# Layer A: the v-tile moves go from the scalar queue to the sync queue, interleaved with an unrolled weight-load sequence

A Trainium2 kernel in raw Bass, reviewed for correctness before it was run.

## The reference

~~~python
import jax, jax.numpy as jnp
from jax import lax
import numpy as np
D_MODEL = 1024
BATCH = 1
SEQ = 512
DEPTH = 4
N_MIXERS = 3
N_A_LAYERS = (DEPTH + 2) // 3
N_B_LAYERS = (DEPTH + 1) // 3
N_C_LAYERS = DEPTH // 3
NORM_EPS = 1e-6
NEG_BIG = -1e30
LB_FLOOR = 1e-30
A_WIDTH = D_MODEL
A_HEAD_DIM = 128
A_HEADS = A_WIDTH // A_HEAD_DIM
A_CHUNK = 64
B_HEAD_DIM = 64
B_HEADS = D_MODEL // B_HEAD_DIM
B_WIDTH = B_HEADS * B_HEAD_DIM
DILATED_GROUPS = ((128, 1), (512, 4), (2048, 16))
B_N_GROUPS = len(DILATED_GROUPS)
ALIBI_MAX_EXP = 8.0
C_WIDTH = D_MODEL
C_CHUNK = 128
C_GROUPS = 8
C_GROUP_DIM = C_WIDTH // C_GROUPS
kernel_name = 'hybrid_hgrn2_dilated_gmlp'
def rms_norm(x, w):
    xf = x.astype(jnp.float32)
    y = xf * lax.rsqrt(jnp.mean(xf * xf, axis=-1, keepdims=True) + NORM_EPS)
    return (y * w.astype(jnp.float32)).astype(x.dtype)
def layer_norm(x, w, b):
    xf = x.astype(jnp.float32)
    mu = jnp.mean(xf, axis=-1, keepdims=True)
    xc = xf - mu
    y = xc * lax.rsqrt(jnp.mean(xc * xc, axis=-1, keepdims=True) + NORM_EPS)
    return (y * w.astype(jnp.float32) + b.astype(jnp.float32)).astype(x.dtype)
def hgrn2_mixer(h, w_in, lower_bound, o_norm_w, w_out):
    bsz, seq, _ = h.shape
    n_chunks = seq // A_CHUNK
    q, f, inp_v, g = jnp.split(h @ w_in, 4, axis=-1)
    f32 = jnp.float32
    q = jax.nn.silu(q.astype(f32))
    f = f.astype(f32)
    lb = lower_bound.astype(f32)
    k = (1.0 - lb) * jax.nn.sigmoid(-f)
    log_f = jnp.logaddexp(jnp.log(jnp.maximum(lb, LB_FLOOR)),
                          jnp.log1p(-lb) + jax.nn.log_sigmoid(f))
    def heads(t):
        return t.reshape(bsz, n_chunks, A_CHUNK, A_HEADS, A_HEAD_DIM).transpose(1, 0, 3, 2, 4)
    xs = (heads(q), heads(k), heads(inp_v.astype(f32)), heads(log_f))
    causal = jnp.tril(jnp.ones((A_CHUNK, A_CHUNK), dtype=bool))
    def chunk_step(state, inp):
        qc, kc, vc, lc = inp
        b = jnp.cumsum(lc, axis=-2)
        diff = b[..., :, None, :] - b[..., None, :, :]
        decay = jnp.exp(jnp.where(causal[:, :, None], diff, NEG_BIG))
        scores = jnp.einsum('bhtk,bhsk,bhtsk->bhts', qc, kc, decay)
        o = scores @ vc + jnp.einsum('bhtk,bhkv->bhtv', qc * jnp.exp(b), state)
        b_last = b[..., -1:, :]
        state = (jnp.exp(b_last[..., 0, :])[..., None] * state
                 + jnp.einsum('bhsk,bhsv->bhkv', kc * jnp.exp(b_last - b), vc))
        return state, o
    state0 = jnp.zeros((bsz, A_HEADS, A_HEAD_DIM, A_HEAD_DIM), f32)
    _, o = lax.scan(chunk_step, state0, xs)
    o = o.transpose(1, 0, 3, 2, 4).reshape(bsz, seq, A_HEADS, A_HEAD_DIM)
    o = rms_norm(o, o_norm_w).reshape(bsz, seq, A_WIDTH)
    y = (o * jax.nn.silu(g.astype(f32))).astype(h.dtype)
    return y @ w_out
def dilated_window_attention(q, k, v, window, dilation, slopes):
    bsz, nh, seq, hd = q.shape
    n_keys = window // dilation
    sub_len = seq // dilation
    n_blk = -(-sub_len // n_keys)
    pad = n_blk * n_keys - sub_len
    def to_blocks(t):
        t = t.reshape(bsz, nh, sub_len, dilation, hd).transpose(0, 1, 3, 2, 4)
        t = jnp.pad(t, ((0, 0), (0, 0), (0, 0), (0, pad), (0, 0)))
        return t.reshape(bsz, nh, dilation, n_blk, n_keys, hd)
    def with_prev(t):
        prev = jnp.pad(t, ((0, 0), (0, 0), (0, 0), (1, 0), (0, 0), (0, 0)))[:, :, :, :-1]
        return jnp.concatenate([prev, t], axis=-2)
    qb = to_blocks(q)
    kb = with_prev(to_blocks(k))
    vb = with_prev(to_blocks(v))
    scores = jnp.einsum('bhrnid,bhrnjd->bhrnij', qb, kb).astype(jnp.float32) * (hd ** -0.5)
    qi = jnp.arange(n_keys)[:, None]
    kj = jnp.arange(2 * n_keys)[None, :]
    dist = n_keys + qi - kj
    key_idx = (jnp.arange(n_blk)[:, None, None] - 1) * n_keys + kj
    valid = (dist >= 0) & (dist <= n_keys) & (key_idx >= 0)
    alibi = -slopes.astype(jnp.float32)[:, None, None, None, None] * (dist * dilation).astype(jnp.float32)
    scores = jnp.where(valid, scores + alibi, NEG_BIG)
    lse = jax.nn.logsumexp(scores, axis=-1)
    p = jnp.exp(scores - lse[..., None])
    o = jnp.einsum('bhrnij,bhrnjd->bhrnid', p.astype(v.dtype), vb)
    o = o.reshape(bsz, nh, dilation, n_blk * n_keys, hd)[:, :, :, :sub_len]
    o = o.transpose(0, 1, 3, 2, 4).reshape(bsz, nh, seq, hd)
    lse = lse.reshape(bsz, nh, dilation, n_blk * n_keys)[..., :sub_len]
    lse = lse.transpose(0, 1, 3, 2).reshape(bsz, nh, seq)
    return o, lse
def dilated_attention_mixer(h, w_in, q_norm_w, k_norm_w, w_out):
    bsz, seq, _ = h.shape
    proj = h @ w_in
    n_qkv = 3 * B_N_GROUPS * B_WIDTH
    qkv = proj[..., :n_qkv].reshape(bsz, seq, B_N_GROUPS, 3, B_HEADS, B_HEAD_DIM)
    g = proj[..., n_qkv:]
    n_total = B_N_GROUPS * B_HEADS
    slopes = jnp.exp2(-ALIBI_MAX_EXP * jnp.arange(1, n_total + 1, dtype=jnp.float32) / n_total)
    slopes = slopes.reshape(B_N_GROUPS, B_HEADS)
    outs, lses = [], []
    for gi, (window, dilation) in enumerate(DILATED_GROUPS):
        q = rms_norm(qkv[:, :, gi, 0], q_norm_w[gi]).transpose(0, 2, 1, 3)
        k = rms_norm(qkv[:, :, gi, 1], k_norm_w[gi]).transpose(0, 2, 1, 3)
        v = qkv[:, :, gi, 2].transpose(0, 2, 1, 3)
        o, lse = dilated_window_attention(q, k, v, window, dilation, slopes[gi])
        outs.append(o)
        lses.append(lse)
    weights = jax.nn.softmax(jnp.stack(lses), axis=0)
    o = jnp.einsum('gbhs,gbhsd->bshd', weights.astype(outs[0].dtype), jnp.stack(outs))
    o = o.reshape(bsz, seq, B_WIDTH)
    y = (o.astype(jnp.float32) * jax.nn.silu(g.astype(jnp.float32))).astype(h.dtype)
    return y @ w_out
def spatial_gating_mixer(h, w_in, v_norm_w, v_norm_b, w_s, b_s, w_out):
    bsz, seq, _ = h.shape
    u, v, g = jnp.split(h @ w_in, 3, axis=-1)
    u = jax.nn.gelu(u)
    v = layer_norm(jax.nn.gelu(v), v_norm_w, v_norm_b)
    v = v.reshape(bsz, seq // C_CHUNK, C_CHUNK, C_GROUPS, C_GROUP_DIM)
    w_causal = w_s * jnp.tril(jnp.ones((C_CHUNK, C_CHUNK), dtype=w_s.dtype))
    s = jnp.einsum('gts,bnsgc->bntgc', w_causal, v) + b_s.T[None, None, :, :, None]
    y = u * s.reshape(bsz, seq, C_WIDTH) * jax.nn.silu(g)
    return y @ w_out
def setup_inputs(seed: int = 0) -> dict:
    key = jax.random.key(seed)
    ks = jax.random.split(key, 16)
    nrm = jax.random.normal
    f32 = jnp.float32
    return {
        'x': nrm(ks[0], (BATCH, SEQ, D_MODEL), f32),
        'norm_w': 1.0 + 0.02 * nrm(ks[1], (DEPTH, D_MODEL), f32),
        'a_w_in': nrm(ks[2], (N_A_LAYERS, D_MODEL, 4 * A_WIDTH), f32) * D_MODEL ** -0.5,
        'a_lower_bounds': 0.1 * nrm(ks[3], (N_A_LAYERS, A_WIDTH), f32),
        'a_o_norm_w': 1.0 + 0.02 * nrm(ks[4], (N_A_LAYERS, A_HEAD_DIM), f32),
        'a_w_out': nrm(ks[5], (N_A_LAYERS, A_WIDTH, D_MODEL), f32) * A_WIDTH ** -0.5,
        'b_w_in': nrm(ks[6], (N_B_LAYERS, D_MODEL, (3 * B_N_GROUPS + 1) * B_WIDTH), f32) * D_MODEL ** -0.5,
        'b_q_norm_w': 1.0 + 0.02 * nrm(ks[7], (N_B_LAYERS, B_N_GROUPS, B_HEAD_DIM), f32),
        'b_k_norm_w': 1.0 + 0.02 * nrm(ks[8], (N_B_LAYERS, B_N_GROUPS, B_HEAD_DIM), f32),
        'b_w_out': nrm(ks[9], (N_B_LAYERS, B_WIDTH, D_MODEL), f32) * B_WIDTH ** -0.5,
        'c_w_in': nrm(ks[10], (N_C_LAYERS, D_MODEL, 3 * C_WIDTH), f32) * D_MODEL ** -0.5,
        'c_v_norm_w': 1.0 + 0.02 * nrm(ks[11], (N_C_LAYERS, C_WIDTH), f32),
        'c_v_norm_b': 0.02 * nrm(ks[12], (N_C_LAYERS, C_WIDTH), f32),
        'c_w_s': nrm(ks[13], (N_C_LAYERS, C_GROUPS, C_CHUNK, C_CHUNK), f32) * C_CHUNK ** -0.5,
        'c_b_s': 1.0 + 0.1 * nrm(ks[14], (N_C_LAYERS, C_GROUPS, C_CHUNK), f32),
        'c_w_out': nrm(ks[15], (N_C_LAYERS, C_WIDTH, D_MODEL), f32) * C_WIDTH ** -0.5,
    }
def reference(x, norm_w, a_w_in, a_lower_bounds, a_o_norm_w, a_w_out,
              b_w_in, b_q_norm_w, b_k_norm_w, b_w_out,
              c_w_in, c_v_norm_w, c_v_norm_b, c_w_s, c_b_s, c_w_out):
    lb_soft = jax.nn.softmax(a_lower_bounds.astype(jnp.float32), axis=0)
    lower_bounds = jnp.cumsum(lb_soft, axis=0) - lb_soft[0]
    for layer in range(DEPTH):
        h = rms_norm(x, norm_w[layer])
        kind, idx = layer % N_MIXERS, layer // N_MIXERS
        if kind == 0:
            y = hgrn2_mixer(h, a_w_in[idx], lower_bounds[idx], a_o_norm_w[idx], a_w_out[idx])
        elif kind == 1:
            y = dilated_attention_mixer(h, b_w_in[idx], b_q_norm_w[idx], b_k_norm_w[idx], b_w_out[idx])
        else:
            y = spatial_gating_mixer(h, c_w_in[idx], c_v_norm_w[idx], c_v_norm_b[idx],
                                     c_w_s[idx], c_b_s[idx], c_w_out[idx])
        x = x + y.astype(x.dtype)
    return x
_drawn_inputs = setup_inputs
def setup_inputs(seed=0):
    import zlib
    import numpy as np
    out = dict(_drawn_inputs(seed))
    spreads = {}
    factors = {'a_lower_bounds': 8.0,
     'a_o_norm_w': 3.845,
     'b_q_norm_w': 8.0,
     'b_k_norm_w': 8.0,
     'c_v_norm_w': 8.0,
     'c_v_norm_b': 8.0}
    for name, (base, spread) in spreads.items():
        noise = np.random.default_rng([zlib.crc32(name.encode()), seed]).standard_normal(out[name].shape)
        drawn = base * np.exp(spread * noise) if base else spread * noise
        out[name] = __import__('jax').numpy.asarray(drawn.astype(out[name].dtype))
    for name, factor in factors.items():
        out[name] = (out[name] * factor).astype(out[name].dtype)
    return out
~~~

## The kernel before

This version passed the check below.

Parts that the change does not touch are left out, as marked.

~~~python
from contextlib import ExitStack
import numpy as np
import concourse.bass as bass
from concourse import mybir
F32 = mybir.dt.float32
F32R = mybir.dt.float32r
U8 = mybir.dt.uint8
ALU = mybir.AluOpType
ACT = mybir.ActivationFunctionType
AX = mybir.AxisListType.X
P = 128
D = 1024
S = 512
KT = D // P
TT = S // P
HEADS = D // P
EPS = 1e-6
LB_FLOOR = 1e-30
RAW = 4
HALF = 4
SLOTS = 2 * HALF
A_PARTS = (1, 0, 2, 3)
B_PARTS = (0, 1, 3, 4, 2, 5, 8, 6, 7, 9)
B_RING = (0, 1, 4, 5, 2, 6, 7, 4, 5, 3)
A_CHUNKS, B_CHUNKS, OUT_CHUNKS = len(A_PARTS), len(B_PARTS), 8
OUT_RING = (0, 1, 4, 5, 2, 3, 6, 7)
WIDE = 4
OUT_UNITS = 2 * WIDE
FINAL = tuple(WIDE + 1 + t for t in range(TT))
LOWER, UPPER = 0, 2
C_V_CHUNKS, C_UG_CHUNKS = 8, 16
LEVELS = 7
QUADS = (2, 8, 32)
WINDOW = 32
WINDOWS = P // WINDOW
VISIT_ENDS = (WINDOWS, 2 * WINDOWS, 3 * WINDOWS, 4 * WINDOWS)
BLOCKS_OF = (((0, 0), (1, 0)), ((2, 0), (3, 0)), ((0, 1), (1, 1), (2, 1)), ((3, 1), (0, 2), (1, 2), (2, 2), (3, 2)))
BLOCK_ORDER = ((0, 0), (1, 0), (2, 0), (3, 0), (2, 1), (3, 1), (3, 2), (0, 1), (1, 1), (2, 2), (3, 3), (3, 4))
G_STEPS = VISIT_ENDS[-1]
KEPT = 2 + 3 * (len(QUADS) - 1)
MOVES = 5
SPREAD = 2
QUAD_MASK = 3 * WINDOW // 2
QUAD_AT = ((1, 0), (0, 192), (1, 192))
MASKS = WINDOW + WINDOW // 2 + QUAD_MASK * (len(QUADS) - 1)
SCRATCH = 15664
SMALL_CONSTANTS = 10
GELU_SCALE = 2 * (2 / np.pi) ** 0.5
MASKED = -3e38
DIL = (1, 4, 16)
V_MOVES = 16 * 16
B_UNITS = 8
B_BANKS = B_UNITS + 2
V0_BANK, GATE_BANK = 4, 9
UNIT_BANK = (0, 1, 2, 3, 5, 6, 7, 8)
B_TURNS = 7
QK_TURNS = (0, 1, 2, 3, 5, 6, 7)
B_SLOTS = 4
SCORES_AT = (4, 26)
BIAS_AT = (4.5, 9.0, 26.5, 26.7)
EXPS_AT = (8.5, 16.5, 30, 36)
NORMAL_AT = (10.4, 18, 34, 44.1)
TURN_AT = (15, 23, 40, 49)
VALUES_AT = (26, 53)
LAYER_IN = (HEADS * A_CHUNKS, HEADS * B_CHUNKS, C_V_CHUNKS + C_UG_CHUNKS, HEADS * A_CHUNKS)
IN0 = [sum(LAYER_IN[:n]) + OUT_CHUNKS * n for n in range(4)]
OUT0 = [IN0[n] + LAYER_IN[n] for n in range(4)]
ACC_OF = (HEADS * A_CHUNKS, HEADS * B_BANKS, 2 * TT + C_UG_CHUNKS, HEADS * A_CHUNKS)
# ... lines 69 to 84 left out
def shape_constants():
# ... lines 86 to 105 left out
    slopes = np.tile(np.exp2(-8.0 * n / 48).astype(np.float32), (P, 1))
# ... lines 107 to 109 left out
def build(nc, x, norm_w, a_w_in, a_lower_bounds, a_o_norm_w, a_w_out, b_w_in, b_q_norm_w, b_k_norm_w,
# ... lines 111 to 113 left out
    def sb(name, shape, dt=F32):
        return ctx.enter_context(nc.sbuf_tensor(name, shape, dt))
    def sem(name):
        return ctx.enter_context(nc.semaphore(name))
    with ctx:
# ... lines 119 to 135 left out
        with nc.sbuf_tensor("e_op", [P, 2, TT, KT, P], F32R) as e_op:
# ... lines 137 to 211 left out
        ps = [ctx.enter_context(nc.psum_tensor(f"ps{n}", [P, S], F32)) for n in (0, 1)]
        scores2 = ctx.enter_context(nc.psum_tensor("scores2", [P, 2 * S], F32))
        ps += [scores2[:, 0:S], scores2[:, S:2 * S]]
        ps += [ctx.enter_context(nc.psum_tensor(f"ps{n}", [P, S], F32)) for n in range(4, 8)]
# ... lines 216 to 279 left out
        rs_done = sem("rs_done")
        o_ready = sem("o_ready")
        sq_done = sem("sq_done")
        oms_done = sem("oms_done")
# ... lines 284 to 341 left out
        def landed(n0, per, j, par, c):
            n = n0 + per * par + c
            return n % RAW, 16 * (n // RAW + 1) + 16 * (2 * per // RAW) * j
        def chunk(n0, per, j, par, c):
            return n0 + per * par + c + 2 * per * j
# ... lines 347 to 384 left out
        def by_residue(bank):
            return bank[:].rearrange("p (r a) -> p r a", r=DIL[1])
        def tile_token(tokens):
            return tokens.rearrange("p (t a r) -> p t r a", t=TT, r=DIL[1])
        def tile_residue(tokens):
            return tokens.rearrange("p (r t a) -> p t r a", t=TT, r=DIL[1])
        def by_tile(bank):
            return bank[:].rearrange("p (t r a) -> p t r a", t=TT, r=DIL[1])
        def wide_bank(n, t):
            return acc[t] if t < 2 else ((obank, spare) if n == 2 else score)[t - 2]
        def v_bank(u):
            return (acc[0], acc[1], score[0], score[1])[u % 4][:]
        @block.sync
        def _(sp):
            def load(slot, src, n):
                if static(n):
                    if n >= RAW:
                        sp.wait_ge(lo_done, n - (RAW - 1))
                    sp.dma_start(raw[:, slot], src).then_inc(raw_landed[slot], 16)
                else:
                    split = sp.to_reg(n - (RAW - 1))
                    sp.dma_start(raw[:, slot], src).wait_op(lo_done, split, "sem-ge").then_inc(raw_landed[slot], 16)
            def load_columns(n0, w, cols):
                for c, col in enumerate(cols):
                    load((n0 + c) % RAW, columns(w, col), n0 + c)
            def load_first(n, chunks):
                for c in chunks:
                    w, col = ((a_w_in[n // 3], A_PARTS[c] * D) if n % 3 == 0 else
                              (b_w_in[0], B_PARTS[c] * D) if n == 1 else (c_w_in[0], D + c * P))
                    load((IN0[n] + c) % RAW, columns(w, col), IN0[n] + c)
            def load_layer(n, w, parts):
                per = len(parts)
                def body(j, par, proj, mix, end):
                    if proj:
                        for c, part in enumerate(parts):
                            if static(j) and j == 0 and par == 0 and c < (RAW if n else 2):
                                continue
                            col = j * (2 * P) + (part * D + par * P)
                            if not static(col):
                                col = sp.snap(col)
                            load(landed(IN0[n], per, j, par, c)[0], columns(w, col), chunk(IN0[n], per, j, par, c))
                iterations(body)
            sp.dma_start(norm_row, norm_w[0:1, :]).then_inc(s_nrow, 16)
            for t in range(TT):
                sp.dma_start(xt[:, t], x[0, t * P:(t + 1) * P, :]).then_inc(s_x[t], 16)
                if t in (1, 2):
                    load(t - 1, columns(a_w_in[0], A_PARTS[t - 1] * D), t - 1)
            for n in range(layers):
                w_out = (a_w_out, b_w_out, c_w_out, a_w_out)[n][n // 3]
                if n:
                    load_first(n, (0, 1))
                    sp.wait_ge(y_lo, KT * n)
                    sp.dma_start(norm_b, norm_w[n:n + 1, :].to_broadcast([P, D])).then_inc(s_normw, 16)
                    load_first(n, (2, 3))
                if n % 3 == 0:
                    load_layer(n, a_w_in[n // 3], A_PARTS)
                if n == 1:
                    sp.wait_ge(y_done, KT)
                    sp.dma_start(b_dist, c_negdist).then_inc(s_dist, 16)
                    load_layer(n, b_w_in[0], B_PARTS)
                if n == 2:
                    sp.wait_ge(y_done, 2 * KT)
                    sp.dma_start(causal, c_causal).then_inc(s_cvec, 16)
                    sp.dma_start(c_ws, c_w_s[0].rearrange("g t s -> t g s")).then_inc(s_cvec, 16)
                    sp.dma_start(c_bs, c_b_s[0:1].to_broadcast([P, HEADS, P])).then_inc(s_cvec, 16)
                    load_columns(IN0[n] + RAW, c_w_in[0], [D + c * P for c in range(RAW, C_V_CHUNKS)])
                    load_columns(IN0[n] + C_V_CHUNKS, c_w_in[0],
                                 [part * D + g * P for g in range(HEADS) for part in (0, 2)])
                load_columns(OUT0[n], w_out, [c * P for c in range(OUT_CHUNKS)])
            pieces = [(t, slice(0, D), FINAL[t]) for t in range(TT - 1)]
            pieces += [(TT - 1, slice(0, 768), FINAL[-1]), (TT - 1, slice(768, D), FINAL[-1] + 1)]
            for t, cols, units in pieces:
                sp.wait_ge(x_new, (layers - 1) * OUT_UNITS + units)
                sp.dma_start(out[0, t * P:(t + 1) * P, cols], xt[:, t, cols]).then_inc(s_out, 16)
            sp.wait_ge(s_out, 16 * len(pieces))
        @block.gpsimd
        def _(pool):
            pool.dma_start(ident[:], c_ident).then_inc(s_ident, 16)
            pool.dma_start(vec_rows[0:16, :], a_lower_bounds.rearrange("l (h p) -> (l h) p", p=P)).then_inc(s_const, 16)
            pool.dma_start(vec_rows[16:18, :], a_o_norm_w).then_inc(s_const, 16)
            pool.dma_start(vec_rows[24:32, :], c_v_norm_w.rearrange("l (g p) -> (l g) p", p=P)).then_inc(s_const, 16)
            pool.dma_start(vec_rows[32:40, :], c_v_norm_b.rearrange("l (g p) -> (l g) p", p=P)).then_inc(s_const, 16)
            for e in range(2):
                pool.dma_start(vec_rows[18:21, e * 64:(e + 1) * 64], b_q_norm_w[0]).then_inc(s_const, 16)
                pool.dma_start(vec_rows[21:24, e * 64:(e + 1) * 64], b_k_norm_w[0]).then_inc(s_const, 16)
            pool.dma_start(perm[:], c_perm).then_inc(s_const, 16)
            pool.dma_start(slope[:], c_slopes).then_inc(s_const, 16)
            pool.dma_start(a_mask[:], c_masks).then_inc(s_mask, 16)
            def layer_a(idx):
                H0 = HEADS * idx
                def body(j, par, proj, mix, end):
                    head = j * 2 + par + H0
                    def move_keys(n, k):
                        m = 1 << n
                        nb = S // (2 * m)
                        k = k.rearrange("p (b u m) -> p b u m", u=2, m=m)[:, :, 0, :]
                        nc.gpsimd.tensor_tensor(k, k, totals(par, m, 2)[:, :, 1].unsqueeze(2).to_broadcast([P, nb, m]),
                                                ALU.mult).then_inc(keys_moved, 1)
                    def next_keys(r):
                        m = QUADS[r]
                        nb = S // (4 * m)
                        pool.wait_ge(keys_moved, head * LEVELS + 2 * r + 1)
                        k, to = (k_level(x, par).rearrange("p (b u m) -> p b u m", u=4, m=m) for x in (r, r + 1))
                        near = totals(par, m, 4).rearrange("p b (v u) -> p b v u", u=2)[:, :, :, 1]
# ... lines 489 to 494 left out
                        nc.gpsimd.tensor_tensor(to[:, :, 0], k[:, :, 0],
                                                near[:, :, 0].unsqueeze(2).to_broadcast([P, nb, m]),
                                                ALU.mult).then_inc(keys_moved, 1)
                        pool.wait_ge(keys_moved, head * LEVELS + 2 * r + 2)
                        nc.gpsimd.tensor_tensor(to[:, :, 0], to[:, :, 0], far, ALU.mult).then_inc(keys_moved, 1)
                    if proj:
                        pool.wait_ge(qk_done, head + 1)
                        move_keys(0, a_k[:, par])
                        next_keys(0)
                        if head:
                            pool.wait_ge(kT_ready, head)
                        next_keys(1)
                        pool.wait_ge(g_ready, head * G_STEPS + VISIT_ENDS[3])
                        for n in (5, 6):
                            pool.wait_ge(keys_moved, head * LEVELS + n)
                            move_keys(n, k_level(2, par))
                iterations(body)
# ... lines 512 to 515 left out
        def _(pe):
            def feature_step(bank, ring, k, tokens=slice(0, S)):
                w = (w_hi[:, ring, k, :], w_lo[:, ring, k, :])
                h = (op_hi[:, k, tokens], op_lo[:, k, tokens])
                for p, (a, b) in enumerate(terms(w, h)):
                    last = nc.tensor.matmul(bank, a, b, start=(k == 0 and p == 0), stop=(k == KT - 1 and p == 2))
                return last
            def token_step(bank, slots, k, t, tiled=False):
# ... lines 524 to 530 left out
                else:
                    h = (op_hi[:, k, t * P:(t + 1) * P], op_lo[:, k, t * P:(t + 1) * P])
                for p, (a, b) in enumerate(terms(h, w)):
                    last = nc.tensor.matmul(bank, a, b, start=(k == 0 and p == 0), stop=(k == KT - 1 and p == 2))
                return last
# ... lines 536 to 565 left out
            def wide(n, k, tiles):
                pe.wait_ge(y_lo, KT * n + k + 1)
                if k == 0:
                    pe.wait_ge(lo_done, OUT0[n] + 4)
                for t in tiles:
                    last = token_step(wide_bank(n, t)[:], LOWER, k, t)
                    if k == KT - 1:
                        last.then_inc(out_ready, 1)
            def output_projection(n):
                wide(n, KT - 1, range(TT))
                pe.wait_ge(lo_done, OUT0[n] + OUT_CHUNKS)
                for u, t in enumerate(range(TT), WIDE):
                    pe.wait_ge(x_new, OUT_UNITS * n + (u - WIDE + 1 if u < WIDE + 2 else u - 1))
                    if n == layers - 1 and t == TT - 1:
# ... lines 580 to 586 left out
            def last_unit(n, u, t):
                for part in range(2):
                    if part:
                        pe.wait_ge(x_new, OUT_UNITS * n + u)
                    slots = slice(UPPER + part * HALF, UPPER + part * HALF + 2)
                    for k in range(KT):
                        last = token_step(acc[(u + part) % 2][:, 0:256], slots, k, t)
                    last.then_inc(out_ready, 1)
            def lead_in(n):
                if n:
                    transpose_x(n, 2)
                for c in range(2):
                    if n % 3 == 0:
                        pe.wait_ge(h_lo, 8 * n + 4)
                        if n:
                            pe.wait_ge(x_new, OUT_UNITS * n - 1 + c)
                        pe.wait_ge(lo_done, IN0[n] + c + 1)
                        for k in range(KT):
                            if n == 0 and c == 1 and k == KT // 2:
# ... lines 606 to 617 left out
                if n % 3 == 0:
                    pe.wait_ge(h_lo, 8 * n + 8)
            def tile_unit(t, part):
                cols = slice(part * 256, part * 256 + 256)
                pe.wait_ge(lo_done, IN0[1] + 2 + 2 * part)
                if part == 0:
                    pe.wait_ge(h_lo, 8 + 2 * t + 2)
# ... lines 625 to 629 left out
            def v_unit(n, q, t):
                u = TT * q + t
                bank = v_bank(u)
                if q == 0:
                    pe.wait_ge(lo_done, IN0[n] + 4)
                    pe.wait_ge(h_lo, 8 * n + 2 * t + 2)
                if u < 2:
# ... lines 637 to 641 left out
                last.then_inc(acc_ready, 1)
            def layer_a(n, idx):
                H0 = HEADS * idx
                def body(j, par, proj, mix, end):
                    i = j * 2 + par
                    h = i + (H0 - 1)
# ... lines 648 to 699 left out
                    def states():
                        pe.wait_ge(kT_done, h + 1)
                        pe.wait_ge(v_landed, V_MOVES * (h + 1))
                        pe.wait_ge(sd_done, h * KEPT + KEPT)
                        for t in range(TT - 1):
# ... lines 705 to 707 left out
                    def values():
# ... lines 709 to 712 left out
                        for t in range(TT):
                            to = obank[:, t * P:(t + 1) * P]
                            last = nc.tensor.matmul(to, a_sd[:, t], a_vt[:, t], start=True, stop=(t == 0))
                            if t:
                                last = nc.tensor.matmul(to, a_q2[:, 0, t * P:(t + 1) * P], a_st[:, t - 1],
                                                        start=False, stop=True)
                        last.then_inc(o_ready, 1)
                    def turn_o():
                        pe.wait_ge(on_done, h)
# ... lines 722 to 726 left out
                    def bank_free(c):
                        first = static(i) and i == 0
                        if c == 0 and not first:
                            pe.wait_ge(v_act, i + H0)
                        if c == 1 and not first:
                            pe.wait_ge(gate_done, i + H0)
# ... lines 733 to 737 left out
                    def gate_bank(*ks):
                        for k in ks:
                            if k == 0:
                                pe.wait_ge(lo_done, chunk(IN0[n], len(A_PARTS), HEADS // 2 - 1, 1, 3) + 1)
                                pe.wait_ge(q_done, H0 + HEADS)
                            last = feature_step(acc[1][:], a_last_ring(1, 3), k)
# ... lines 744 to 747 left out
                    def first_tile(*ks):
                        for k in ks:
                            if k == 0:
                                pe.wait_ge(v_act, h + 1)
                            wide(n, k, (0,))
                    def third_tile(*ks):
# ... lines 754 to 808 left out
                    for ks in range(len(A_PARTS) * KT):
# ... lines 810 to 814 left out
                        elif proj and not (last_proj and c == 3):
                            if k == 0:
                                pe.wait_ge(lo_done, chunk(IN0[n], len(A_PARTS), j, par, c) + 1)
                                bank_free(c)
                            last = feature_step(acc[c % 2][:], a_ring(par, c), k)
# ... lines 820 to 824 left out
            def layer_b(n):
                def body(j, par, proj, mix, end):
                    i = j * 2 + par
                    h = i - 1
# ... lines 829 to 980 left out
                    for ks in range(begin, B_BANKS * KT):
                        v, k = divmod(ks, KT)
                        if proj:
                            bank = acc[v % 2]
                            if k == 0:
                                upto = {0: 3, V0_BANK: 4, V0_BANK + 1: 8, GATE_BANK: 9}
                                if v in upto:
                                    pe.wait_ge(lo_done, chunk(IN0[n], len(B_PARTS), j, par, upto[v]) + 1)
                                bank_free(v)
                            tiled = static(i) and i == 0 and v < TT
# ... lines 991 to 1007 left out
            def layer_c(n):
# ... lines 1009 to 1030 left out
                for q in range(2):
                    pe.wait_ge(lo_done, IN0[n] + 4 * q + 4)
                    for t in range(0 if q else 2, TT):
                        v_unit(n, q, t)
# ... lines 1035 to 1038 left out
                for p in range(C_V_CHUNKS // 2, LAYER_IN[n] // 2):
                    for c in range(2):
                        pe.wait_ge(lo_done, IN0[n] + 2 * p + c + 1)
                        if c == 0:
                            pe.wait_ge(gelu_done, 5 if p == 4 else 4 + p)
# ... lines 1044 to 1057 left out
            for n in range(layers):
                lead_in(n)
                if n % 3 == 0:
                    layer_a(n, n // 3)
                elif n == 1:
                    layer_b(n)
                else:
# ... lines 1065 to 1067 left out
        def _(act):
# ... lines 1069 to 1075 left out
            def split_pair(n0, p):
                for c in (2 * p, 2 * p + 1):
                    split_hi((n0 + c) % RAW, 16 * ((n0 + c) // RAW + 1), c_ring(c), None)
            def split_out(n, chunks):
                for c in chunks:
                    at = OUT0[n] + c
                    split_hi(at % RAW, 16 * (at // RAW + 1), OUT_RING[c], None)
            def split_first(n, chunks):
                for c in chunks:
                    at = IN0[n] + c
                    split_hi(at % RAW, 16 * (at // RAW + 1), first_ring(c), None)
            def square(n, t):
                if n == 0:
# ... lines 1089 to 1139 left out
                nc.scalar.activation(h_part(hi_bufs, n, t, half), turned_part(n, t, half),
                                     ACT.Copy).then_inc(h_hi, 1)
            def h_hi_parts(n, t):
                for half in range(2):
                    h_hi_part(n, t, half)
            def split_y(n, k):
                act.wait_ge(y_done, KT * n + k + 1)
                nc.scalar.activation(op_hi[:, k], y[:, k], ACT.Copy).then_inc(y_hi, 1)
            def output_chunks(n):
                split_out(n, (7,))
                if n + 1 < layers:
                    act.wait_ge(out_ready, OUT_UNITS * n + WIDE)
                    split_first(n + 1, (0, 1, 2, 3) if n == 1 else (0, 1))
            def layer_a(n, idx):
                H0, A0, per = HEADS * idx, ACC0[n], len(A_PARTS)
                def body(j, par, proj, mix, end):
                    i = j * 2 + par
                    h = i + (H0 - 1)
                    later = not static(h) or h > H0
                    def gate_sigmoid():
                        act.wait_ge(acc_ready, i * 4 + A0)
                        if not static(h) or h > 0:
                            act.wait_ge(gate_done, h)
                        nc.scalar.activation(a_sig[:, 1], acc[1][:], ACT.Sigmoid).then_inc(g_act, 1)
                    def freed_y(*ks):
                        for k in ks:
                            act.wait_ge(h_free, (KT - 1) * (2 * idx) + k + 1)
                            split_y(n, k)
                    if mix and proj:
                        gate_sigmoid()
                    def move_v():
                        act.wait_ge(v_act, i + H0 + 1)
                        if i + H0:
                            act.wait_ge(o_ready, i + H0)
                        for q in range(4):
                            rows = slice(q * WINDOW, (q + 1) * WINDOW)
                            for w in range(WINDOWS):
                                of = a_v[rows, par].rearrange("a (t w b) -> a w t b", t=TT, w=WINDOWS)[:, w]
                                nc.scalar.dma_start(a_vt[w * WINDOW:(w + 1) * WINDOW, :, rows], of).then_inc(v_landed, 16)
                    def k_out():
                        act.wait_ge(kT_ready, h + 1)
                        if later:
                            act.wait_ge(kv_ready, h)
                        nc.scalar.activation(a_kt, spare[:, 0:3 * P].rearrange("p (t c) -> p t c", t=3),
                                             ACT.Copy).then_inc(kT_done, 1)
                    def root(of):
                        act.wait_ge(oms_done, of + 1)
                        if not static(of) or of > 0:
                            act.wait_ge(rs_done, of)
                        nc.scalar.activation(a_ss[:, 1], a_ss[:, 0], ACT.Sqrt, scale=1.0 / P,
                                             bias=eps[:]).then_inc(oroot_done, 1)
                    def spread_windows():
                        act.wait_ge(sd_done, h * KEPT + KEPT)
                        for w in range(WINDOWS):
                            of = slice(w * WINDOW, (w + 1) * WINDOW)
                            last = nc.scalar.activation(a_sd[of, :, of], a_sw[of], ACT.Copy)
                        last.then_inc(sd_spread, 1)
                    def keep_blocks():
                        act.wait_ge(g_ready, h * G_STEPS + G_STEPS)
                        act.wait_ge(sd_done, h * KEPT + 5)
                        if later:
                            act.wait_ge(o_ready, h)
                        for group, tiles, w, at in ((0, slice(0, 2), 0, 0), (1, slice(2, 4), 0, 0), (2, slice(0, 3), 1, 0),
                                                    (3, slice(3, 4), 1, 0), (3, slice(0, 4), 2, 64)):
                            wide, count = (3 - w) * WINDOW, tiles.stop - tiles.start
                            at += QUAD_AT[-1][1]
                            of = score[1][group * WINDOW:(group + 1) * WINDOW, at:at + count * wide]
                            last = nc.scalar.activation(a_sd[w * WINDOW:(w + 1) * WINDOW, tiles, (w + 1) * WINDOW:],
                                                        of.rearrange("p (t c) -> p t c", t=count), ACT.Copy)
                        last.then_inc(sd_spread, 1)
                    last_proj = static(i) and i == HEADS - 1
                    if mix and not proj:
                        freed_y(0, 1, 2)
                        gate_sigmoid()
                        freed_y(3, 4, 5)
                        root(h - 1)
                        keep_blocks()
                        split_out(n, (4,))
                        spread_windows()
                    if proj:
                        if static(i) and i == 0:
                            if n:
# ... lines 1222 to 1224 left out
                        ring = a_last_ring if static(i) and i == HEADS - 1 else a_ring
                        split_chunks(IN0[n], per, j, par, (2, 3), ring)
                        act.wait_ge(acc_ready, i * 4 + (A0 + 1))
                        if not (static(i) and i < 2):
# ... lines 1229 to 1232 left out
                        nc.scalar.activation(a_sig[:, 2], acc[0][:], ACT.Sigmoid, scale=-1.0).then_inc(f_act, 1)
                        if last_proj:
                            split_out(n, (0,))
                        if mix:
                            keep_blocks()
                            spread_windows()
                        act.wait_ge(acc_ready, i * 4 + (A0 + 2))
                        if not (static(i) and i + H0 == 0):
                            act.wait_ge(q_done, i + H0)
                        nc.scalar.activation(a_sig[:, 0], acc[1][:], ACT.Sigmoid).then_inc(q_act, 1)
                        if last_proj:
                            split_out(n, (1,))
                        if mix:
                            k_out()
                        if not last_proj:
                            split_chunks(IN0[n], per, j if par == 0 else j + 1, 1 - par, (0, 1), a_ring)
                    if mix and not proj:
                        k_out()
                    if mix and not proj:
                        freed_y(6)
                        split_out(n, (5, 6))
                    if last_proj:
                        act.wait_ge(acc_ready, i * 4 + (A0 + 3))
                        split_out(n, (2,))
                    if last_proj:
                        split_out(n, (3,))
                    if mix:
                        act.wait_ge(o_ready, h + 1)
                        if not static(h) or h > 0:
                            act.wait_ge(oms_done, h)
                        nc.scalar.activation(a_sq, obank[:].rearrange("p (t c) -> p t c", t=TT),
                                             ACT.Square).then_inc(sq_done, 1)
                    if proj:
                        move_v()
                    if mix and not last_proj:
                        root(h)
                iterations(body)
            def layer_b(n):
                B0, per = ACC0[n], len(B_PARTS)
                def body(j, par, proj, mix, end):
                    i = j * 2 + par
                    h = i - 1
                    later = not static(h) or h > 0
                    prev = 1 - par
                    def qk_out(b, h=h, later=later):
                        act.wait_ge(qkT_ready, h * B_TURNS + (b + 1))
                        if later:
                            act.wait_ge(s_ready, h * 8)
                            if b < 2:
                                act.wait_ge(bo_ready, h * B_SLOTS)
                        g, part = divmod(b, 2)
                        col = 18 + 3 * part + g
                        of, to = turn[b % 2][:], b_qk[:, b]
                        if g < 2 and static(h) and h == 0:
                            of, to = by_tile(turn[b % 2]), (tile_token, tile_residue)[g](to)
                        elif g == 0:
                            of, to = by_residue(turn[b % 2]), by_token(to)
                        nc.scalar.activation(to, of, ACT.Copy, scale=vec[:, col:col + 1]).then_inc(qkT_done, 1)
                    def v_out():
                        act.wait_ge(qkT_ready, h * B_TURNS + B_TURNS)
                        if later:
                            act.wait_ge(bo_ready, h * B_SLOTS - 2)
                        nc.scalar.activation(b_v0, turn[0][:].rearrange("p (t c) -> p t c", t=TT),
                                             ACT.Copy).then_inc(qkT_done, 1)
                    def exps(w, units):
                        act.wait_ge(m_done, h * B_SLOTS + (w + 1))
# ... lines 1299 to 1306 left out
                    def p_out(w):
                        act.wait_ge(pT_ready, h * 8 + (2 * w + 1))
                        if w > 1 or w == 0 and later:
                            act.wait_ge(bo_ready, h * B_SLOTS + w - 1)
                        first = keys_from(w)
# ... lines 1312 to 1365 left out
                    def chunks(cs, free):
                        if free is not None:
                            act.wait_ge(acc_ready, i * B_BANKS + (B0 + free))
                        split_chunks(IN0[n], per, j, par, cs, b_ring)
                    def freed_y(k):
                        act.wait_ge(h_free, KT + k)
                        split_y(n, k)
                    if mix and not proj:
                        both = (0, 1)
                        qk_out(2)
# ... lines 1376 to 1399 left out
                    def next_chunk(c):
# ... lines 1401 to 1403 left out
                        else:
                            split_chunks(IN0[n], per, j if par == 0 else j + 1, 1 - par, (c,), b_ring)
                    plan = []
                    if proj:
                        if static(i) and i == 0:
                            for t in (2, 3):
# ... lines 1410 to 1516 left out
        def _(dve):
# ... lines 1518 to 1600 left out
            def bounds():
# ... lines 1602 to 1625 left out
                step(nc.vector.tensor_scalar(bound[:, 1], bound[:, 2], -1.0, 1.0, ALU.mult, ALU.add))
            def layer_a(n, idx):
                H0, A0 = HEADS * idx, ACC0[n]
                nc.vector.memset(a_ones, 1.0)
                nc.vector.memset(a_sw, 0.0)
                nc.vector.memset(a_sd, 0.0).then_inc(sd_zero, 1)
                dve.wait_ge(sd_zero, idx + 1)
                def body(j, par, proj, mix, end):
                    i = j * 2 + par
                    h = i + (H0 - 1)
# ... lines 1636 to 1669 left out
                    def turn_v():
                        dve.wait_ge(acc_ready, i * 4 + (A0 + 3))
                        if i + H0 > 1:
                            dve.wait_ge(v_landed, V_MOVES * (i + H0 - 1))
                        nc.vector.transpose(a_v[:, par], acc[0][:]).then_inc(v_act, 1)
                    def taken(g):
                        dve.wait_ge(g_ready, h * G_STEPS + VISIT_ENDS[g])
# ... lines 1677 to 1686 left out
                    def far_queries(r):
                        m = QUADS[r]
                        nb = S // (4 * m)
                        dve.wait_ge(queries_moved, head * MOVES + r + 1)
                        q, far = (q_level(r, par)[:, x].rearrange("p (b u m) -> p b u m", u=4, m=m) for x in range(2))
                        nc.vector.tensor_tensor(far[:, :, 1:3], q[:, :, 2:4],
                                                totals(par, m, 4)[:, :, 1:3].unsqueeze(3).to_broadcast([P, nb, 2, m]),
                                                ALU.mult).then_inc(far_done, 1)
                    def farthest_queries(r):
                        m = QUADS[r]
                        nb = S // (4 * m)
                        far = q_level(r, par)[:, 1].rearrange("p (b u m) -> p b u m", u=4, m=m)
                        dve.wait_ge(far_done, head * 6 + 2 * r + 1)
                        to = far[:, :, 3]
                        if m == WINDOW:
# ... lines 1702 to 1705 left out
                    def next_queries(r):
# ... lines 1707 to 1711 left out
                        if r == 1 and head:
                            dve.wait_ge(o_ready, head)
                        nc.vector.tensor_copy(to[:, :, 0], q[:, :, 0])
                        nc.vector.tensor_tensor(to[:, :, 1], q[:, :, 1], first.unsqueeze(2).to_broadcast([P, nb, m]), ALU.mult)
                        dve.wait_ge(far_done, head * 6 + 2 * r + 2)
                        nc.vector.tensor_tensor(to[:, :, 2:4], far[:, :, 1:4:2],
                                                first.unsqueeze(2).unsqueeze(3).to_broadcast([P, nb, 2, m]),
# ... lines 1719 to 1743 left out
                    def carry():
                        dve.wait_ge(kv_ready, h + 1)
                        if later:
                            dve.wait_ge(o_ready, h)
                        nc.vector.tensor_copy(a_st[:, 0], score[0][:, 0:P]).then_inc(st_step, 1)
                        for t in (1, 2):
# ... lines 1750 to 1866 left out
            def layer_b(n):
                B0 = ACC0[n]
                dve.wait_ge(s_dist, 16)
                def body(j, par, proj, mix, end):
                    i = j * 2 + par
                    h = i - 1
# ... lines 1873 to 2174 left out
_INPUTS = ("x", "norm_w", "a_w_in", "a_lower_bounds", "a_o_norm_w", "a_w_out", "b_w_in", "b_q_norm_w",
           "b_k_norm_w", "b_w_out", "c_w_in", "c_v_norm_w", "c_v_norm_b", "c_w_s", "c_b_s", "c_w_out")
def kernel(**inputs):
# ... lines 2178 to 2182 left out
    args = [nc.dram_tensor(name, a.shape, mybir.dt.from_np(a.dtype), kind="ExternalInput").ap()
            for name, a in arrays.items()]
    result = nc.dram_tensor("out_0", (1, S, D), F32, kind="ExternalOutput").ap()
# ... lines 2186 to 2189 left out
~~~

## The change

The sixteen small DMAs per head that carry the transposed v from `a_v` into `a_vt` leave the scalar engine, which is busy with activations and splits, and are issued by the sync engine instead. The sync engine's layer-A loads become one sequence over eight heads and the eight output-weight chunks. Each head's move is inserted at a fixed place in that sequence, behind the same `v_act` and `o_ready` waits as before. On the scalar engine the square root then follows the squares directly.

~~~diff
--- before.py
+++ after.py
@@ -411,8 +411,29 @@
                 for c in chunks:
                     w, col = ((a_w_in[n // 3], A_PARTS[c] * D) if n % 3 == 0 else
                               (b_w_in[0], B_PARTS[c] * D) if n == 1 else (c_w_in[0], D + c * P))
                     load((IN0[n] + c) % RAW, columns(w, col), IN0[n] + c)
+            def move_v(idx, i):
+                head = HEADS * idx + i
+                sp.wait_ge(v_act, head + 1)
+                if head:
+                    sp.wait_ge(o_ready, head)
+                for q in range(4):
+                    rows = slice(q * WINDOW, (q + 1) * WINDOW)
+                    for w in range(WINDOWS):
+                        of = a_v[rows, i % 2].rearrange("a (t w b) -> a w t b", t=TT, w=WINDOWS)[:, w]
+                        sp.dma_start(a_vt[w * WINDOW:(w + 1) * WINDOW, :, rows], of).then_inc(v_landed, 16)
+            def load_a(n, w, w_out):
+                idx = n // 3
+                for r in range(HEADS + 2):
+                    for c, part in enumerate(A_PARTS):
+                        if r >= HEADS:
+                            load_columns(OUT0[n] + (r - HEADS) * 4 + c, w_out, [((r - HEADS) * 4 + c) * P])
+                        elif r or c >= (RAW if n else 2):
+                            load_columns(IN0[n] + r * 4 + c, w, [part * D + r * P])
+                        if c == 1 and r >= 3:
+                            move_v(idx, r - 3)
+                move_v(idx, HEADS - 1)
             def load_layer(n, w, parts):
                 per = len(parts)
                 def body(j, par, proj, mix, end):
                     if proj:
@@ -436,9 +457,9 @@
                     sp.wait_ge(y_lo, KT * n)
                     sp.dma_start(norm_b, norm_w[n:n + 1, :].to_broadcast([P, D])).then_inc(s_normw, 16)
                     load_first(n, (2, 3))
                 if n % 3 == 0:
-                    load_layer(n, a_w_in[n // 3], A_PARTS)
+                    load_a(n, a_w_in[n // 3], w_out)
                 if n == 1:
                     sp.wait_ge(y_done, KT)
                     sp.dma_start(b_dist, c_negdist).then_inc(s_dist, 16)
                     load_layer(n, b_w_in[0], B_PARTS)
@@ -449,9 +470,10 @@
                     sp.dma_start(c_bs, c_b_s[0:1].to_broadcast([P, HEADS, P])).then_inc(s_cvec, 16)
                     load_columns(IN0[n] + RAW, c_w_in[0], [D + c * P for c in range(RAW, C_V_CHUNKS)])
                     load_columns(IN0[n] + C_V_CHUNKS, c_w_in[0],
                                  [part * D + g * P for g in range(HEADS) for part in (0, 2)])
-                load_columns(OUT0[n], w_out, [c * P for c in range(OUT_CHUNKS)])
+                if n % 3:
+                    load_columns(OUT0[n], w_out, [c * P for c in range(OUT_CHUNKS)])
             pieces = [(t, slice(0, D), FINAL[t]) for t in range(TT - 1)]
             pieces += [(TT - 1, slice(0, 768), FINAL[-1]), (TT - 1, slice(768, D), FINAL[-1] + 1)]
             for t, cols, units in pieces:
                 sp.wait_ge(x_new, (layers - 1) * OUT_UNITS + units)
@@ -1166,17 +1188,8 @@
                             act.wait_ge(h_free, (KT - 1) * (2 * idx) + k + 1)
                             split_y(n, k)
                     if mix and proj:
                         gate_sigmoid()
-                    def move_v():
-                        act.wait_ge(v_act, i + H0 + 1)
-                        if i + H0:
-                            act.wait_ge(o_ready, i + H0)
-                        for q in range(4):
-                            rows = slice(q * WINDOW, (q + 1) * WINDOW)
-                            for w in range(WINDOWS):
-                                of = a_v[rows, par].rearrange("a (t w b) -> a w t b", t=TT, w=WINDOWS)[:, w]
-                                nc.scalar.dma_start(a_vt[w * WINDOW:(w + 1) * WINDOW, :, rows], of).then_inc(v_landed, 16)
                     def k_out():
                         act.wait_ge(kT_ready, h + 1)
                         if later:
                             act.wait_ge(kv_ready, h)
@@ -1261,12 +1274,10 @@
                         if not static(h) or h > 0:
                             act.wait_ge(oms_done, h)
                         nc.scalar.activation(a_sq, obank[:].rearrange("p (t c) -> p t c", t=TT),
                                              ACT.Square).then_inc(sq_done, 1)
-                    if proj:
-                        move_v()
-                    if mix and not last_proj:
-                        root(h)
+                        if not last_proj:
+                            root(h)
                 iterations(body)
             def layer_b(n):
                 B0, per = ACC0[n], len(B_PARTS)
                 def body(j, par, proj, mix, end):
~~~

## The check

The check is the build for the chip, then a run in the instruction-level simulator with its race detector on. The run must end, and the outputs must be finite and agree with the reference within bounds. The ways it can end:

A. it passes
B. a data race: two accesses to the same memory (SBUF, PSUM or DRAM) that nothing orders, a PSUM bank conflict among them
C. a semaphore race: a wait that different increments can meet, or an increment or clear that is not ordered with a wait and can change what the wait sees
D. deadlock or hang: instructions wait on each other for ever, whether the build finds the cycle, the simulator stops, or the run times out
E. NaN or inf turns up in an output or on the way
F. wrong values: finite, but they differ from the reference by more than the check allows
G. a read of memory that was never written or still holds another tile's data, or an access out of bounds
H. the build refuses the kernel: no space, an operand or instruction that the hardware rules do not allow, or a check of the builder such as low-precision accumulation
I. the chip stops the program with an error

## The review, before the run

**Load addresses and slots (safe).** `part * D + r * P` equals the old `j * (2 * P) + part * D + par * P`. Chunk number `IN0[n] + r * 4 + c` equals `chunk(...)`, and the slot is still n % 4. The skip `c >= (RAW if n else 2)` at r = 0 matches the old one. Rows r = 8 and 9 give output chunks 0..7, and `if n % 3:` prevents a second load.

**Counts on `v_landed` (safe).** Each head issues 4 x 4 DMAs of 16, which is 256 = `V_MOVES`. r = 3..9 moves heads 0..6 and the trailing call moves head 7. The Trainium skill's "DMA: Bandwidth & Descriptors" warns about two transfers in flight sharing one semaphore. Here head i+1's move waits `o_ready` >= i+1, which follows PE's wait for head i's full count.

**Buffers (safe).** A write to `a_vt` follows `values` of the previous head through `o_ready`. A read of `a_v[:, i % 2]` follows `v_act`, and its reuse follows DVE's wait for `V_MOVES * (i + H0 - 1)`. In layer 3, `v_act` >= 9 also puts the move after DVE and PE have entered that layer. SP's `y_done` wait before `b_dist` covers the last moves of layer 0.

**Scalar engine (safe).** `root(h)` keeps its condition, mix and not last_proj. The visible activations carry their own waits (`q_done`, `kv_ready`, `oms_done`, `gate_done`), so none seems to lean on the removed ones. Both issuing queues are HWDGE and the access patterns are unchanged, so operand legality and values do not change.

**Progress of the sync queue (doubtful).** SP now executes loads and moves in one order, and each load waits `lo_done >= n - 3`. Take layer 0 and head 0:

- `move_v(0, 0)` stands after the load of chunk 13, which is r = 3, c = 1.
- That load waits `lo_done` >= 10, so chunk 9 (head 2, c = 1) must already be split into hi and lo.
- ACT makes the hi half of head i+1's chunks 0 and 1 in iteration i. Chunk 9 therefore belongs to iteration 1, after `k_out()`.
- Iteration 1 also mixes head 0. PE's `states()` waits `v_landed` >= 256, which only this move can provide.

In general, head i's move needs the lo split of head i+2's chunk 1. That split falls in iteration i+1, the iteration that consumes head i's v. The old ACT code issued the move at the end of iteration i. The matching place in the SP sequence is r = i + 2, not r = i + 3.

ACT itself makes progress: it splits those chunks before it waits `o_ready` >= h + 1. `k_out` needs only PE work that precedes `states`. The cycle closes if DVE, in program order, reaches something that depends on `states` before that lo split. There are three candidates:

- `carry()` waits `kv_ready` >= h + 1, the result of `states`.
- `next_queries(1)` waits `o_ready` >= head, the result of `values`.
- `turn_v()` waits for the third projection. That closes the cycle if PE runs `states` before that projection ends and DVE runs `turn_v` before the split.

The loop is then: SP waits `lo_done`, DVE waits PE, and PE waits `v_landed` from SP. In the old version none of these orders mattered, because the move did not sit behind the loads. DVE's schedule is in the omitted lines. The hi halves become available at about the time `carry` does, so either order is plausible, and both chunks 0 and 1 must come first.

The tail is similar. Head 6's move needs the lo halves of output chunks 0 and 1, and head 7's needs chunks 0..3. The latter are required by `wide` at `OUT0[n] + 4` anyway.

The place that deserves the least trust is `if c == 1 and r >= 3: move_v(idx, r - 3)`. Even if DVE's order is favourable, v arrives late, behind two 512 KiB loads.

Chances: A 38%, B 4%, C 2%, D 52%, E 1%, F 1%, G 1%, H 1%, I 0%.

Forecast: D

## The result

The version deadlocked.

~~~text
DeadlockException: Deadlock detected!
simulate(): machine quiescent with 20 timeline(s) still parked — deadlock:
  core 0 I-11977: parked on SemWait { wait: SyncWait { sync_type: semaphore, id: 158, ant_name: Some("kv_ready"), wait_mode: sem_ge_imm, wait_value: Some(1), wait_reg: None }, receive_overhead_ns: 7 }
  core 0 I-11979: parked on DeviceAcquire { device: Engine { engine: DVE, component: WAIT_STAGE }, role: OTHER, parts: DeviceParts { mask: 65535, mode: 0 } }
  core 0 I-11981: parked on DeviceAcquire { device: Engine { engine: DVE, component: WAIT_STAGE }, role: OTHER, parts: DeviceParts { mask: 65535, mode: 0 } }
  core 0 I-11983: parked on DeviceAcquire { device: Engine { engine: DVE, component: WAIT_STAGE }, role: OTHER, parts: DeviceParts { mask: 65535, mode: 0 } }
  core 0 I-11985: parked on DeviceAcquire { device: Engine { engine: DVE, component: WAIT_STAGE }, role: OTHER, parts: DeviceParts { mask: 65535, mode: 0 } }
  core 0 I-11987: parked on DeviceAcquire { device: Engine { engine: DVE, component: WAIT_STAGE }, role: OTHER, parts: DeviceParts { mask: 65535, mode: 0 } }
  core 0 I-11988: parked on DeviceAcquire { device: Engine { engine: DVE, component: WAIT_STAGE }, role: OTHER, parts: DeviceParts { mask: 65535, mode: 0 } }
  core 0 I-11990: parked on DeviceAcquire { device: Engine { engine: DVE, component: WAIT_STAGE }, role: OTHER, parts: DeviceParts { mask: 65535, mode: 0 } }
  core 0 I-11992: parked on DeviceAcquire { device: Engine { engine: DVE, component: WAIT_STAGE }, role: OTHER, parts: DeviceParts { mask: 65535, mode: 0 } }
  core 0 I-11998: parked on DeviceAcquire { device: Engine { engine: DVE, component: ISSUE_QUEUE }, role: OTHER, parts: DeviceParts { mask: 65535, mode: 0 } }
  core 0 I-1482: parked on SemWait { wait: SyncWait { sync_type: semaphore, id: 152, ant_name: Some("v_landed"), wait_mode: sem_ge_imm, wait_value: Some(256), wait_reg: None }, receive_overhead_ns: 12 }
  core 0 I-15141: parked on DeviceAcquire { device: Engine { engine: Activation, component: WAIT_STAGE }, role: OTHER, parts: DeviceParts { mask: 65535, mode: 0 } }
  core 0 I-78: parked on SemWait { wait: SyncWait { sync_type: semaphore, id: 118, ant_name: Some("lo_done"), wait_mode: sem_ge_imm, wait_value: Some(9), wait_reg: None }, receive_overhead_ns: 0 }
  core 0 I-816: parked on SemWait { wait: SyncWait { sync_type: semaphore, id: 153, ant_name: Some("g_ready"), wait_mode: sem_ge_imm, wait_value: Some(32), wait_reg: None }, receive_overhead_ns: 8 }
  core 0 I-9666: parked o
~~~

## The repair

A later version passed the same check. Against the failing version:

~~~diff
--- before.py
+++ after.py
@@ -424,21 +424,20 @@
                         sp.dma_start(a_vt[w * WINDOW:(w + 1) * WINDOW, :, rows], of).then_inc(v_landed, 16)
             def load_a(n, w, w_out):
                 idx = n // 3
                 for r in range(HEADS + 2):
                     for c, part in enumerate(A_PARTS):
                         if r >= HEADS:
                             load_columns(OUT0[n] + (r - HEADS) * 4 + c, w_out, [((r - HEADS) * 4 + c) * P])
                         elif r or c >= (RAW if n else 2):
                             load_columns(IN0[n] + r * 4 + c, w, [part * D + r * P])
-                        if c == 1 and r >= 3:
-                            move_v(idx, r - 3)
-                move_v(idx, HEADS - 1)
+                        if c == 1 and r >= 2:
+                            move_v(idx, r - 2)
             def load_layer(n, w, parts):
                 per = len(parts)
                 def body(j, par, proj, mix, end):
                     if proj:
                         for c, part in enumerate(parts):
                             if static(j) and j == 0 and par == 0 and c < (RAW if n else 2):
                                 continue
                             col = j * (2 * P) + (part * D + par * P)
                             if not static(col):
~~~

## Why

**The fault.** In `load_a`, head i's move (heads 0 to 6) stands behind two loads of row r = i + 3:

`if c == 1 and r >= 3:` / `move_v(idx, r - 3)`

The sync queue runs in order, and each load from chunk 4 on first waits `sp.wait_ge(lo_done, n - (RAW - 1))`, which is n - 3. For layer 0, `IN0[0]` is 0. Row r = 3 loads chunk 12 (c = 0), then chunk 13 (c = 1), and only then calls `move_v(0, 0)`.

**Matching the message, waiter by waiter.**

- **Sync queue.** `I-78` waits `lo_done` >= 9. Since n - 3 = 9, this is the load of chunk 12. PE asks for the same value before it uses chunk 8, but PE is parked elsewhere. The load of chunk 11 waited for 8 and has passed, so the count is exactly 8. Taking one increment per chunk, as these waits do, both halves of chunks 0..7 (heads 0 and 1) are done. Chunk 8, the first of head 2, is not. `move_v(0, 0)` lies further down the queue and has not been issued.
- **PE.** `I-1482` waits `v_landed` >= 256. `states()` has `pe.wait_ge(v_landed, V_MOVES * (h + 1))`, which is 256 for h = 0. `turn_v` can also ask for 256, but it belongs to DVE, which is parked elsewhere. In the lines shown, only `move_v` raises this semaphore.
- **DVE.** `I-11977` waits `kv_ready` >= 1. `carry()` has `dve.wait_ge(kv_ready, h + 1)`, which is 1 for h = 0. The DVE entries after it are queued behind it.

**The cycle.** The sync queue waits at chunk 12 for the lo half of chunk 8. DVE waits in `carry()` for the state products of head 0. PE waits in `states()`, ahead of those products, for v of head 0. The sync queue holds that move behind chunks 12 and 13.

Two links rest on omitted lines: that `states()` raises `kv_ready`, and that DVE makes the lo half of chunk 8 after `carry()` of head 0. The first is supported by `k_out`, which waits `kv_ready` before it overwrites `a_kt`. The second fits the parked list and the repair.

The wait `g_ready` >= 32 fits `pool.wait_ge(g_ready, head * G_STEPS + VISIT_ENDS[3])` with head = 1. It looks like a follower of the stop, not a cause.

**The repair.** `if c == 1 and r >= 2:` with `move_v(idx, r - 2)` places head 0's move after chunk 9, whose load needs `lo_done` >= 6. That asks for chunks 0..5. ACT makes the hi halves of chunks 4 and 5 in iteration 0, before any head is mixed. In general, head i's move now needs the split of head i + 1's chunk 1, no longer that of head i + 2. This restores the order the scalar queue had, where the move came at the end of iteration i.

Rows 2..9 now move heads 0..7, so the trailing `move_v(idx, HEADS - 1)` had to go. Left in, it would move head 7 twice. Head 7's move now follows output chunk 5, whose load needs, of the output chunks, only 0 and 1 split.

The repair breaks the cycle itself. It changes no semaphore value and removes no wait, and the repaired version passed.

The re-indented `root(h)`, the removal of `move_v` from the scalar engine and `if n % 3:` stay as they were in the failing version. The repaired version passed with all of them in place, so none of them stops the kernel by itself; taking the move off the scalar queue mattered only through the place it was given in the sync queue.

**Not settled.** The list is cut off, so the wait that holds ACT is not shown, nor whether ACT had made the hi half of chunk 8. Whether the old tail, with head 7's move after output chunk 7, would have hung on its own was not run.

## On a chip

The same loop of semaphore waits would hang a chip: the execute would end in a timeout, because no order of events inside the engines lets the sync queue reach the move. This rests on the code's in-order waits and on the Trainium skill's "Debugging Trainium Hangs", which lists an unsatisfiable set of semaphore waits as a cause of hangs; no chip run is shown.

## The review in hindsight

The forecast was right. The deciding step was "head i's move needs the lo split of head i+2's chunk 1. That split falls in iteration i+1, the iteration that consumes head i's v." It also gave the place the repair uses, "r = i + 2, not r = i + 3", and its first candidate, `carry()` on `kv_ready`, is the wait DVE was parked on.

The review named the load directly in front of the move, chunk 13 with `lo_done` >= 10, and added that "both chunks 0 and 1 must come first". Both hold. The queue stopped at the earlier of the two loads, chunk 12 with `lo_done` >= 9, because chunk 8 was not yet split.

The 52% on D, no higher, goes with DVE's order, which is in omitted lines. The review said so and left it open, which was fair.

## What to carry to other kernels

When work moves from one engine's queue to another, it inherits every wait that stands before it in the new queue. List those waits with their values. For each one, find the trip in which it is met and compare it with the trip that needs the moved work.

With a ring of RAW slots, a load of chunk n waits for the consumer of chunk n - RAW. Work placed behind such a load therefore depends on that consumer having run. Check that the waits of all loads in front of the move can be met before its own consumer blocks. Check the other direction too: the move's own waits, here `v_act` and `o_ready`, hold back every load behind it, so none of those loads may be needed for them to be met.
